# A change to a kernel

A Trainium2 kernel in Tile. Each change is traced through the code before it is run; then its result is given, and at the end why.

## The inputs

From the reference program:

~~~python
D_MODEL = 1024
BATCH = 1
SEQ = 128
DEPTH = 1
DEC_BATCH = 1
DEC_SEQ = 1024
PAST_LEN = 128
GRID_W = 64
GLA_HEADS = 4
GLA_DK = D_MODEL // 16
GLA_DV = D_MODEL // 8
GLA_LOWRANK = 16
GLA_GATE_NORM = 16.0
HGRN_HEADS = 4
HGRN_EXPAND = D_MODEL // 8
HGRN_DV = D_MODEL // 8
GLA_KW = GLA_HEADS * GLA_DK
GLA_VW = GLA_HEADS * GLA_DV
HGRN_KW = HGRN_HEADS * HGRN_EXPAND
HGRN_VW = HGRN_HEADS * HGRN_DV
IN_SIZES = (GLA_KW, GLA_KW, GLA_VW, GLA_VW, 2 * GLA_LOWRANK, HGRN_KW, 2 * HGRN_KW, HGRN_VW, HGRN_VW)
IN_WIDTH = GLA_KW * 2 + GLA_VW * 2 + 2 * GLA_LOWRANK + HGRN_KW * 3 + HGRN_VW * 2
FFN_HIDDEN = ((8 * D_MODEL // 3 + 127) // 128) * 128
CONV_W = 3
CHUNK = 16
EPS = 1e-6
kernel_name = 'hybrid_gla_hgrn2_diffusion_step'
_drawn_inputs = setup_inputs
def setup_inputs(seed: int = 0) -> dict:
    key = jax.random.key(seed)
    ks = jax.random.split(key, 24)
    n = lambda i, shape: jax.random.normal(ks[i], shape, jnp.float32)
    return {
        'x_prompt': n(0, (BATCH, SEQ, D_MODEL)),
        'x_sample': n(1, (DEC_BATCH, DEC_SEQ, D_MODEL)),
        'state_gla': 0.5 * n(2, (DEC_BATCH, DEPTH, 2, GLA_HEADS, GLA_DK, GLA_DV)),
        'state_hgrn': 0.5 * n(3, (DEC_BATCH, DEPTH, 2, HGRN_HEADS, HGRN_EXPAND, HGRN_DV)),
        'c': n(4, (DEC_BATCH, D_MODEL)),
        'c_ctx': n(5, (D_MODEL,)),
        'w_ada': 0.5 * D_MODEL ** -0.5 * n(6, (DEPTH, D_MODEL, 6 * D_MODEL)),
        'b_ada': 0.02 * n(7, (DEPTH, 6 * D_MODEL)),
        'norm1': 1.0 + 0.02 * n(8, (DEPTH, D_MODEL)),
        'norm2': 1.0 + 0.02 * n(9, (DEPTH, D_MODEL)),
        'w_in': D_MODEL ** -0.5 * n(10, (DEPTH, D_MODEL, IN_WIDTH)),
        'w_gla_up': GLA_LOWRANK ** -0.5 * n(11, (DEPTH, 2, GLA_LOWRANK, GLA_KW)),
        'b_gla': 0.1 * n(12, (DEPTH, 2, GLA_KW)),
        'hgrn_lb': 0.5 * n(13, (DEPTH + 1, 2, HGRN_KW)),
        'gla_norm': 1.0 + 0.02 * n(14, (DEPTH, GLA_DV)),
        'hgrn_norm': 1.0 + 0.02 * n(15, (DEPTH, HGRN_DV)),
        'w_out': D_MODEL ** -0.5 * n(16, (DEPTH, D_MODEL, D_MODEL)),
        'w_ffn_up': D_MODEL ** -0.5 * n(17, (DEPTH, D_MODEL, 2 * FFN_HIDDEN)),
        'ffn_conv': (CONV_W * CONV_W) ** -0.5 * n(18, (DEPTH, CONV_W, CONV_W, 2 * FFN_HIDDEN)),
        'b_ffn_conv': 0.02 * n(19, (DEPTH, 2 * FFN_HIDDEN)),
        'w_ffn_down': FFN_HIDDEN ** -0.5 * n(20, (DEPTH, FFN_HIDDEN, D_MODEL)),
        'final_norm': 1.0 + 0.02 * n(21, (D_MODEL,)),
    }
def setup_inputs(seed=0):
    import zlib
    import numpy as np
    out = dict(_drawn_inputs(seed))
    spreads = {}
    factors = {'state_gla': 8.0,
     'state_hgrn': 7.513,
     'norm2': 8.0,
     'gla_norm': 8.0,
     'hgrn_norm': 8.0,
     'b_ffn_conv': 8.0,
     'final_norm': 2.749}
    for name, (base, spread) in spreads.items():
        noise = np.random.default_rng([zlib.crc32(name.encode()), seed]).standard_normal(out[name].shape)
        drawn = base * np.exp(spread * noise) if base else spread * noise
        out[name] = __import__('jax').numpy.asarray(drawn.astype(out[name].dtype))
    for name, factor in factors.items():
        out[name] = (out[name] * factor).astype(out[name].dtype)
    return out
~~~

## The kernel

This version passes the check below. Parts that the changes do not touch are left out, as marked.

~~~python
from contextlib import ExitStack, nullcontext
from itertools import chain
import concourse.bass as bass
import concourse.tile as tile
from concourse import mybir
from concourse._compat import with_exitstack
F32 = mybir.dt.float32
F32R = mybir.dt.float32r
BF16 = mybir.dt.bfloat16
U8 = mybir.dt.uint8
AF = mybir.ActivationFunctionType
ALU = mybir.AluOpType
# ... lines 13 to 15 left out
D = 1024
NS = 1024
NT = 1152
NTILE = 9
KT = 8
BL = 384
# ... lines 22 to 40 left out
def kernel_body(ctx: ExitStack, tc: tile.TileContext, ins, outs, stop=None):
    nc = tc.nc
    y_prompt, y_sample, new_gla, new_hgrn = outs
    def pool(stack, name, bufs, space=None, side=None):
        kw = {} if space is None else {"space": space}
        if side is not None:
# ... lines 47 to 79 left out
    slots = {"w": [wpa], "raw": [rawp], "n": 0, "fixed": None, "raws": [], "hold": False, "held": []}
    def turn(key):
        slots["n"] += 1
        return slots[key][slots["n"] // 2 % len(slots[key])]
    def next_raw():
        slots["raws"].append(slots["raws"].pop(0))
        return slots["raws"][-1]
    def load_w(srcs, shape, eng, high=nc.scalar):
        if slots["fixed"]:
            raw = next_raw()
            hi, lo = slots["fixed"].pop(0)
            slots["fixed"].append((hi, lo))
        else:
            wp = turn("w")
            raw = turn("raw").tile([P] + shape, F32, name="raw", tag="raw")
# ... lines 95 to 105 left out
        if slots["hold"]:
            slots["held"].append(split)
# ... lines 108 to 113 left out
    def reload_w_out(f):
        slots["n"] += 1
# ... lines 116 to 141 left out
    def seq_cols(c):
        seq.append((1, lambda: w_cols(w_in, c, nc.gpsimd)))
    def seq_wide(c):
        seq.append((2, lambda: w_wide(w_in, [c], nc.gpsimd)))
    stored = set()
    def seq_w_out(*fs):
        for f in fs:
            stored.add(len(seq))
            seq.append((1, lambda f=f: split_w_out(f)))
# ... lines 151 to 172 left out
    def held_cols():
        slots["hold"] = True
        w = w_cols(w_in, 3616 + 3 * P, nc.gpsimd)
        slots["hold"] = False
        return w
    seq.append((1, held_cols))
    n_in = len(seq)
    for f in (0, 1, 2, 7):
        seq.append((1, lambda f=f: reload_w_out(f)))
    seq.append((1, lambda: reload_w_out(0)))
# ... lines 183 to 214 left out
    def seq_product(p):
        for j in range(NPAIR):
            seq.append((1, lambda j=j: load_pair(p, j)))
    for p in (1, 2, 6):
        seq_product(p)
    seq.append((0, lambda: split_prompt()))
    for f in range(NHID):
        seq.append((1, lambda f=f: w_rows(w_down, f, nc.vector)))
    for p in (7, 5, 4, 3):
        seq_product(p)
    pos = {"used": 0, "issued": 0, "got": [], "end": n_in + 3, "slots": 3}
    def prefetch_w(limit=99):
        slots = 0
        k = pos["used"]
        while k < pos["end"] and slots + seq[k][0] <= min(limit, pos["slots"]):
            slots += seq[k][0]
            if k >= pos["issued"]:
                pos["got"].append(seq[k][1]())
                pos["issued"] = k + 1
            k += 1
    def next_w():
        prefetch_w()
        while pos["used"] in stored:
            pos["used"] += 1
            prefetch_w()
        pos["used"] += 1
        return pos["got"][pos["used"] - 1]
    def next_ws(n):
        prefetch_w()
        pos["used"] += n
        return pos["got"][pos["used"] - n : pos["used"]]
# ... lines 246 to 305 left out
    col = {}
    for nm, ap, n in (
# ... lines 308 to 312 left out
        ("hgrn_norm", ins["hgrn_norm"], 1),
        ("conv_b", ins["b_ffn_conv"].rearrange("o (k p) -> (o k) p", p=P), 44),
    ):
        nc.scalar.dma_start(vrow[r : r + n, :], ap)
        col[nm] = r
# ... lines 318 to 323 left out
    def rstd_of(sq_pool, x, tag, junk=None):
        if junk is None:
# ... lines 326 to 345 left out
    for i in range(2):
        ps = (ps_a, ps_mm)[i].tile([2 * 32, 512], F32, name="ada", tag=("ada", "mm")[i])
        psA.append(ps)
# ... lines 349 to 370 left out
    prefetch_w(1)
    for t in (3, 4, 5, 0, 1, 2):
        load_x(t)
        if t == 5:
            prefetch_w(2)
# ... lines 376 to 380 left out
    def ada_first(i):
# ... lines 382 to 386 left out
        for v in range(2):
            nc.vector.scalar_tensor_tensor(
# ... lines 389 to 391 left out
                vcol[:, col["norm1"] + 4 * i : col["norm1"] + 4 * i + 4],
# ... lines 393 to 397 left out
    l0 = vcol[:, col["lb"] : col["lb"] + 8]
    l1 = vcol[:, col["lb"] + 8 : col["lb"] + 16]
# ... lines 400 to 409 left out
    def modulate(g, xns, s, b, hi, lo, psum, tpool, lo_eng, each=None, t_act=(), kts=range(KT)):
        for kt in kts:
# ... lines 412 to 416 left out
            parts = [(0, BL, 1)] if g < 2 else [(0, 2 * P, 1), (2 * P, BL, 0)]
            for c0, c1, v in parts:
# ... lines 419 to 427 left out
            for (c0, c1, hp_), (_, _, lp_) in zip(h_, l_):
                nc.scalar.activation(hp_, t[:, c0:c1], AF.Copy)
                split_lo(lo_eng[kt % len(lo_eng)], lp_, t[:, c0:c1], hp_)
            if each is not None:
# ... lines 432 to 450 left out
    for g in (2, 1, 0):
# ... lines 452 to 457 left out
        def lr_part(kt, t):
            parts_lr.append((kt, t))
# ... lines 460 to 462 left out
            while parts_lr:
                kt, t = parts_lr.pop()
                j = kt % 4
                with tc.issue_after(last.ins) if last is not None else nullcontext():
# ... lines 467 to 484 left out
                ((ps_o, "o"), (ps_lv, "lv")),
                tp,
                (nc.vector,) if g == 2 and i == 0 else (nc.gpsimd, nc.vector),
                lr_part,
                (1, 3, 5) if g == 2 else (2, 5),
                range(4 * i, 4 * i + 4),
            )
        lrs = tp.tile([P, BL], F32, name="lrs", tag="lrs", bufs=1)
        nc.scalar.activation(lrs, plr, AF.Copy)
        nc.scalar.dma_start(scr_lr[g], lrs)
        if g == 2:
            wq = next_w()
            first_q[2] = evac(proj_d(wq, 2), "qj", 0.125)
            wk = next_w()
        elif g == 1:
            first_k[2] = evac(proj_d(wk, 2), "kj")
            first_q[1] = evac(proj_d(wq, 1), "qj", 0.125)
        else:
            first_k[1] = evac(proj_d(wk, 1), "kj")
            first_q[0] = evac(proj_d(wq, 0), "qj", 0.125)
            first_k[0] = evac(proj_d(wk, 0), "kj")
    mraw = wap_.tile([P, 7, P], F32, name="mraw", tag="wa")
    nc.sync.dma_start(mraw, ins["masks"])
    nc.vector.tensor_copy(masks, mraw)
    for j in range(0, P, LB):
        nc.vector.tensor_copy(low_masks[j : j + LB], mraw[j : j + LB, 0:NLOW, j : j + LB])
    es0.close()
    s2 = const.tile([P, KT, 2], F32, name="s2")
    b2 = const.tile([P, KT, 2], F32, name="b2")
    gate1, conv_c, last_head, w_late, again = {}, [], [], {}, {}
    vp = pool(es1, "v", 4)
    fbp = pool(es1, "fb", 2)
    kp = pool(es1, "k", 2)
    ktp = pool(es1, "kt", 2)
    mp = pool(es1, "m15", 3)
    stp = pool(es1, "stt", 23)
    qp = pool(es1, "q", 5)
    sp = pool(es1, "s", 8)
    op_ = pool(es1, "on", 3)
    sm = pool(es1, "small", 4)
    BN = [slice(b * BL, (b + 1) * BL) for b in range(3)]
    ORDER = (2, 1, 0)
    T_ORDER = (6, 7, 8, 3, 4, 5, 0, 1, 2)
    def proj_d_steps(w, b, done):
        hi, lo = w
        ps = ps_mm.tile([P, BL], F32, name="mm", tag="mm")
        n = 0
        for kt in range(KT):
            for a, h in ((hi, h1h), (hi, h1l), (lo, h1h)):
                anchor["fill"] = mm(ps, a[:, kt, :], h[kt][b], start=(n == 0), stop=(n == 23))
                n += 1
            if kt == KT - 1:
                done(ps)
            yield 3 * BL
    def proj_t_steps(w, t, done):
        ps = ps_mm.tile([P, 2 * P], F32, name="mm", tag="mm")
        ts_ = slice(t % 3 * P, (t % 3 + 1) * P)
        n = 0
        for kt in range(KT):
            hi, lo = w[kt // 4]
            for h, a in ((h1h, hi), (h1h, lo), (h1l, hi)):
                anchor["fill"] = mm(
                    ps, h[kt][t // 3][:, ts_], a[:, kt % 4, :], start=(n == 0), stop=(n == 23)
                )
                n += 1
            if kt == KT - 1:
                done(ps)
            yield 3 * 2 * P
    def cols_steps(into, nm, scale=1.0):
        w = next_w()
        for b in ORDER:
            def done(ps, b=b):
                into[b] = evac(ps, nm, scale)
            yield from proj_d_steps(w, b, done)
    def v_steps(into):
        w = next_w()
        vs = [vp.tile([P, NTILE, P], F32, name="v", tag="v") for _ in range(2)]
        into.extend(vs)
        for t in T_ORDER:
            def done(ps, t=t):
# ... lines 565 to 573 stand in the diff
                    anchor["sigmoid"] = nc.scalar.activation(g, ps, AF.Sigmoid)
                nc.vector.scalar_tensor_tensor(
                    g, ps, vcol[:, norm_col : norm_col + 1], g, op0=ALU.mult, op1=ALU.mult
                )
                into[b] = g
            yield from proj_d_steps(w, b, done)
    D_COLS, V_COLS = 9 * KT * BL, 3 * NTILE * KT * 2 * P
    class Group:
        pass
    groups = []
    for n in range(6):
        u = Group()
        u.gla = n < 2
        u.hd = n - 2
        u.tau = n
        u.heads = [(0, 64), (64, P)] if u.gla else [(0, P)]
        u.q, u.k, u.f, u.bb = {}, {}, {}, {}
        u.v, u.g = [], [{} for _ in u.heads]
        u.tot, u.res, u.stf, u.stb = {}, {}, {}, {}
# ... lines 593 to 599 stand in the diff
    IN_ORDER = [(half, f) for half in range(2) for f in range(7)]
    placed = []
    BEHIND = {
        "burst": {12: 3, 14: 6, 16: 9, 18: 12, 20: 16, 22: 20},
        "product": {10: 4, 11: 6, 17: 11, 18: 14, 19: 18},
        "keys": {10: 5, 16: 10, 17: 13, 18: 17},
    }
    def behind(kind, n, at):
        if n < 5 or at not in BEHIND[kind]:
            return nullcontext()
        return tc.issue_after(placed[BEHIND[kind][at]].ins)
    def fill_steps():
        early = []
        for f in range(2):
            early.append(qp.tile([P, 2, BL], F32R, name="me", tag="Q"))
            nc.sync.dma_start(early[f].bitcast(F32), scr_merged[0][0][:, f])
        es_h.close()
        late = again["late"] = pool(ctx, "late", 1, side="right")
        mh7 = late.tile([P, 3, 2, BL], F32R, name="mh7", tag="mh7")
        conv_c.append(late.tile([P, 396], F32, name="convc"))
        gate1[1] = late.tile([P, D], F32, name="gate1_1", tag="gate")
        last_head.extend(mh7[:, b] for b in range(3))
        wop = again["wo"] = pool(es_wo, "wo", 1, side="right")
        mht = pool(es_t, "mht", 3, side="right")
        mhs = pool(es_t, "mhs", 1, side="right")
        evp = pool(es_t, "ev", 2, side="right")
        for g in "BC":
            modr[g] = rawp.tile([P, 512], F32, name="modr", tag="raw")
            nc.sync.dma_start(modr[g], scr_mod[g])
        def load_merged(b, p):
            if p < 3:
                t = mht.tile([P, 2, 2, BL], F32R, name="mh", tag="mh")
                nc.sync.dma_start(t.bitcast(F32), scr_merged[p][b])
            else:
                t = mhs.tile([P, 1, 2, BL], F32R, name="mh6", tag="mh6")
                nc.sync.dma_start(t.bitcast(F32), scr_merged[p][b][:, 0:1])
            for i in range(2 if p < 3 else 1):
                assert (2 * p + i, b) in merged_done
            return t
        assert pos["issued"] == pos["used"] + 2
        ws = dict(enumerate(pos["got"][pos["used"] : pos["used"] + 2]))
        pos["used"] += 2
        ms = [None, load_merged(0, 1), load_merged(0, 2)]
        wos = {f: wop.tile([P, 2, D], F32R, name="wo", tag=f"wo{f}") for f in (3, 5, 4, 6)}
        for f in (3, 5, 4):
            held = nc.sync.dma_start(wos[f].bitcast(F32), scr_wo[f])
        with tc.issue_after(held.ins):
            ws[2] = next_w()
        nc.sync.dma_start(wos[6].bitcast(F32), scr_wo[6])
        ms.append(load_merged(0, 3))
        ws.update({f: (t[:, 0, :], t[:, 1, :]) for f, t in wos.items()})
        ada_cols("B", (2, 3), b2)
        ada_cols("C", (0, 1), s2)
        for v in range(2):
            nc.vector.scalar_tensor_tensor(
                s2[:, :, v], s2[:, :, v], one_c[:, 0:1], vcol[:, col["norm2"] : col["norm2"] + 8], op0=ALU.add, op1=ALU.mult
            )
        gate = gate1[1]
        for j in range(2):
            rr = 32 * j + 1
            nc.sync.dma_start(gate[:, j * 512 : (j + 1) * 512], scr_mod["B"][rr : rr + 1, :].to_broadcast([P, 512]))
        for b in range(2):
            if b == 1:
                ms = [load_merged(b, p) for p in range(4)]
            for i in range(3):
                t = 3 * b + i
                xs = flat(vp.tile([P, NTILE, P], F32, name="v", tag="v"))
                nc.sync.dma_start(xs[:, 0:D], x_src(t))
                ts_ = slice(i * P, (i + 1) * P)
                pss = {}
                order = {0: FIRST, 2: LAST}.get(t, IN_ORDER)
                first = {f for half, f in order if (half, f) == next(x for x in order if x[0] == half)}.pop()
                for half, f in order:
                    cs = slice(half * 512, (half + 1) * 512)
                    if f == first:
                        pss[half] = ps_mm.tile([P, 512], F32, name="mm", tag="mm")
                    ps = pss[half]
                    for n, (a, wi) in enumerate(((0, 0), (0, 1), (1, 0))):
                        lhs = early[f][:, a, ts_] if b == 0 and f < 2 else ms[f // 2][:, f % 2, a, ts_]
                        anchor["fill"] = mm(ps, lhs, ws[f][wi][:, cs], start=(f == first and n == 0), stop=(f == 6 and n == 2))
                    placed.append(anchor["fill"])
                    if f == 6:
                        e = evp.tile([P, 512], F32, name="ev", tag="ev")
                        nc.vector.tensor_tensor(e, ps, gate[:, cs], op=ALU.mult)
                        nc.vector.tensor_tensor(e, e, xs[:, cs], op=ALU.add)
                        nc.gpsimd.dma_start(scr_pre[t][:, cs], e)
                    yield 3 * 512
                if t == 0:
                    cv = ins["ffn_conv"].rearrange("o a b (k p) -> (o a b k) p", p=P)
                    cr = flat(vp.tile([P, NTILE, P], F32, name="v", tag="v"))
                    nc.sync.dma_start(
                        cr[0:99, 0:512].rearrange("r (i p) -> r i p", i=4), cv.rearrange("(i r) p -> r i p", i=4)
                    )
                if t == 2:
                    pt = ps_a.tile([P, 512], F32, name="ada", tag="ada").rearrange("p (j n) -> p j n", j=4)
                    for j in range(4):
                        nc.tensor.transpose(pt[:, j, 0:99], cr[0:99, j * P : (j + 1) * P], ident[0:99, 0:99])
                    nc.vector.tensor_copy(conv_c[0].rearrange("p (j n) -> p j n", j=4), pt[:, :, 0:99])
                if t == 4:
                    pos["end"] = n_in + 4
                    w_late.update({f: ws[f] for f in range(1, 7)})
                    w_late[7] = next_w()
    FILL_COLS = 12 * 21 * 512
    REST_COLS = FILL_COLS // 3
    parts = [(v_steps, (groups[0].v,), V_COLS)]
    pairs = {}
    def part_cols(into, nm, scale=1.0):
        parts.append((cols_steps, (into, nm, scale), D_COLS))
    def part_v(into):
        parts.append((v_steps, (into,), V_COLS))
    def part_g(n):
        u = groups[n]
        for i in range(len(u.heads)):
            parts.append((g_steps, (u.g[i], col["gla_norm" if u.gla else "hgrn_norm"]), D_COLS))
    part_cols(groups[1].q, "qj", 0.125)
    part_cols(groups[1].k, "kj")
    part_v(groups[1].v)
    for n in range(2, 6):
        part_g(n - 2)
        m = groups[n]
        for into, nm in ((m.f, "fj"), (m.bb, "bj"), (m.q, "qj")):
            part_cols(into, nm)
# ... lines 722 to 729 stand in the diff
            yield from fn(*args)
    GOALS = [0] + [c * D_COLS for c in (5.5, 11.5, 18.1, 23.7, 28.6)] + [30 * D_COLS + FILL_COLS - REST_COLS]
    wupp = pool(es1, "wup", 1)
    def start_group(u):
        if u.gla:
            u.wup = wupp.tile([P, 2, P], F32, name="wup4", tag="wup")
            nc.sync.dma_start(u.wup, ins["w_gla_up_pad"][u.tau])
            src = [
                ins["state_gla"][0, 0, d, 2 * u.tau : 2 * u.tau + 2].rearrange("h k v -> (h k) v") for d in range(2)
            ]
            u.new = lambda d: new_gla[0, 0, d, 2 * u.tau : 2 * u.tau + 2].rearrange("h k v -> (h k) v")
        else:
            src = [ins["state_hgrn"][0, 0, d, u.hd] for d in range(2)]
            u.new = lambda d: new_hgrn[0, 0, d, u.hd]
        for d, st, c in ((0, u.stf, 0), (1, u.stb, 7)):
            st[c] = stp.tile([P, P], F32, name="st", tag="st")
            nc.sync.dma_start(st[c], src[d])
    def gates(u, b):
        fb = fbp.tile([P, 2, BL], F32, name="fb", tag="fb")
        k = kp.tile([P, 2, BL], F32, name="k", tag="k")
        if u.gla:
            lrs = op_.tile([P, BL], F32, name="lr", tag="on")
            nc.sync.dma_start(lrs, scr_lr[b])
            pss, bcs = [], []
            for d in range(2):
                ps = ps_o.tile([P, BL], F32, name="o", tag="o")
                mm(ps, u.wup[:, d, :], lrs, start=True, stop=True)
                bc = vcol[:, col["b_gla"] + 2 * d + u.tau : col["b_gla"] + 2 * d + u.tau + 1]
                first = nc.scalar.activation(k[:, d, :], ps, AF.Abs, bias=bc)
                pss.append(ps)
                bcs.append(bc)
            with tc.issue_after(first.ins), after("sigmoid"):
                ld = nc.scalar.preload_act_table_set("natural_log_exp_and_others")
            with tc.issue_after(ld.ins):
                for d in range(2):
                    a = k[:, d, :]
                    f = fb[:, 1 - d, :]
                    nc.scalar.activation(a, a, AF.Exp, scale=-1.0)
                    nc.scalar.activation(a, a, AF.Ln, bias=one_c[:, 0:1])
                    nc.vector.tensor_scalar(f, pss[d], bcs[d], 0.0, op0=ALU.add, op1=ALU.min)
                    nc.vector.tensor_tensor(f, f, a, op=ALU.subtract)
                    anchor["exp"] = nc.scalar.activation(f, f, AF.Exp, scale=1.0 / 16.0)
            nc.scalar.activation(k[:, 0, :], u.k[b], AF.Copy)
            nc.vector.tensor_copy(k[:, 1, :], u.k[b])
            return fb, k, u.k[b]
        for i, src in ((1, u.f[b]), (0, u.bb[b])):
            dd = 0 if i == 1 else 1
            oc = om_c[:, 4 * dd + u.hd : 4 * dd + u.hd + 1]
            lc = lb_c[:, 4 * dd + u.hd : 4 * dd + u.hd + 1]
            with after("exp"):
                nc.scalar.activation(fb[:, i, :], src, AF.Sigmoid)
                nc.scalar.activation(k[:, dd, :], src, AF.Sigmoid, scale=-1.0)
            nc.vector.tensor_scalar(fb[:, i, :], fb[:, i, :], oc, lc, op0=ALU.mult, op1=ALU.add)
            nc.vector.tensor_scalar(k[:, dd, :], k[:, dd, :], oc, None, op0=ALU.mult)
        k0 = flat(sp.tile([P, 3, P], F32, name="k0", tag="S"))
        nc.gpsimd.tensor_tensor(k0, k[:, 0, :], k[:, 1, :], op=ALU.add)
        return fb, k, k0
    def levels(u, b, fb, k, k0):
        q = u.q[b]
        Q = qp.tile([P, 2, BL], F32, name="Q", tag="Q")
        Qf_, kf_, ff_ = flat(Q), flat(k), flat(fb)
        nc.vector.tensor_tensor(Q, fb, q.unsqueeze(1).to_broadcast([P, 2, BL]), op=ALU.mult)
        S = [sp.tile([P, 3, P], F32, name="S", tag="S") for _ in u.heads]
        SL = [S_[:, :, 0:LB] for S_ in S]
        u.res[b] = (S, Q)
        def halves(lev):
            return 1 << lev, BL >> (lev + 1)
        def mixed(src, lev):
            h, NB = halves(lev)
            t = mp.tile([P, BL], F32, name="m15", tag="m15")
            nc.scalar.activation(
                aps(t, 0, [[2 * h, NB], [h, 2], [1, h]]), aps(src, 0, [[2 * h, NB], [BL + h, 2], [1, h]]), AF.Copy
            )
            return t
        def update(lev):
            h, NB = halves(lev)
            mix = [[BL + h, 2], [2 * h, NB], [1, h]]
            qm = aps(Qf_, 0, mix)
            nc.vector.tensor_tensor(qm, qm, aps(ff_, 2 * h - 1, [[BL - h, 2], [2 * h, NB], [0, h]]), op=ALU.mult)
            km = aps(kf_, 0, mix)
# ... lines 810 to 814 left out
        def queries(lev, src, i, j, r0, r1):
            c = i * P + j * LB
            if lev < NLOW:
                h = 1 << max(lev, 0)
                if src is not Q:
# ... lines 820 to 824 left out
            return (src[r0:r1, o] if src is Q else src[r0:r1])[:, c : c + w]
        def burst(*parts):
            widths = [LB << max(lev - NLOW, 0) for lev, _, _ in parts]
            pss = [ps_lv.tile([P, 3 * sum(widths)], F32, name="lv", tag="lv") for _ in u.heads]
            strips, at = [], 0
            for w in widths:
                strips.append([ps[:, at : at + 3 * w].rearrange("p (i n) -> p i n", i=3) for ps in pss])
                at += 3 * w
            last = anchor.get("paced")
            with tc.high_priority(offset=BURST_AHEAD):
                for (lev, keys, src), got in zip(parts[::-1], strips[::-1]):
                    for i in range(3):
                        for j in range(P // LB):
                            js = slice(j * LB, (j + 1) * LB)
                            for ps, (r0, r1) in zip(got, u.heads):
                                with tc.issue_after(last.ins) if last is not None else nullcontext():
# ... lines 841 to 849 left out
        def keep(lev, strip):
            for S_, SL_, ps in zip(S, SL, strip):
# ... lines 852 to 863 left out
        for SL_, ps in zip(SL, diag):
# ... lines 865 to 867 left out
        yield last
        for lev in (1, 3, 5):
# ... lines 870 to 872 left out
            yield last
# ... lines 874 to 877 left out
            if lev == 3:
                for S_, SL_ in zip(S, SL):
# ... lines 880 to 885 left out
            yield last
        yield last
    def state_steps(u, b, k):
        tl = u.tot[b]
        for i in (2, 1, 0):
            c = 3 * b + i
            need = [d for d in range(2) if not (d == 0 and c == 7) and not (d == 1 and c == 0)]
            yield "keys", 0
# ... lines 894 to 900 left out
            if u is groups[5] and c in (3, 1):
                anchor["kept", c] = kept
            yield "product", 0
            for d in need:
                for v, (r0, r1) in zip(u.v, u.heads):
# ... lines 906 to 930 left out
    def out_first(u, i, b):
        r0, r1 = u.heads[i]
        S, Q = u.res[b][0][i], u.res[b][1]
# ... lines 934 to 943 left out
    def out_norm(u, po):
        on = (pjp if u is groups[5] else op_).tile([P, 3, P], F32, name="on", tag="pj" if u is groups[5] else "on")
# ... lines 946 to 953 left out
    def out_inter(u, b):
        Q = u.res[b][1]
        pos_ = [ps_o.tile([P, 3, P], F32, name="o", tag="o") for _ in u.heads]
        for j in range(2 if b == 2 else 3):
            c = 3 * b + j
            for d, st in ((1, u.stf[c]), (0, u.stb[c])):
                for po, (r0, r1) in zip(pos_, u.heads):
# ... lines 961 to 969 left out
    def out_scores(u, b, pos_):
        for S_, v, po in zip(u.res[b][0], u.v, pos_):
# ... lines 972 to 977 left out
    def out_second(u, i, b, on):
# ... lines 979 to 983 left out
        if u is groups[5]:
# ... lines 985 to 987 left out
        if u is groups[2] or u is groups[4]:
# ... lines 989 to 998 left out
    def out_steps(u):
        if u.gla:
            for b, (first, second) in enumerate(((7, 9), (10, 12), (15, 17)) if u.tau == 0 else ((9, 11), (12, 14), (15, 17))):
                yield "half", first
                pos_ = out_inter(u, b)
                yield "full", first
                ons = out_scores(u, b, pos_)
                for i, on in enumerate(ons):
                    yield "full", second
                    out_second(u, i, b, on)
            return
        before = None
        for b in range(3):
            yield "full", 3 + b
            on = out_first(u, 0, b)
            if before is not None:
                yield "full", 4 + b
                out_second(*before)
            before = (u, 0, b, on)
        yield "full", 7
        out_second(*before)
    class Steps:
# ... lines 1021 to 1023 left out
        def step(self, kind, slot=99):
            if self.next is None or self.next[0] != kind or self.next[1] > slot:
# ... lines 1026 to 1028 left out
        def drain(self):
            while self.next is not None:
# ... lines 1031 to 1033 left out
    ada_open = []
    def ada_load(spare=False):
        if ada_todo:
            g, kt, half = ada_todo.pop(0)
            if spare:
                piece = flat(vp.tile([P, NTILE, P], F32, name="v", tag="v"))[:, 0:1024]
                piece = piece.rearrange("p (j n) -> p j n", j=4)
            else:
                piece = rawp.tile([P, 4, 256], F32, name="raw", tag="raw")
            n0 = "ABC".index(g) * 2048
            src = w_ada[kt * P : (kt + 1) * P, n0 : n0 + 2048].rearrange("p (j h n) -> p h j n", j=4, h=2)
            nc.sync.dma_start(piece, src[:, half])
            ada_open.append((g, kt, half, piece))
    def ada_product():
        if not ada_open:
            return
        g, kt, half, piece = ada_open.pop(0)
        if kt == 0 and half == 0:
            ada_ps[g] = ps_a.tile([P, 512], F32, name="ada", tag="ada")
        for j in range(4):
            mm(
                ada_ps[g][32 * j : 32 * j + 32, half * 256 : (half + 1) * 256],
                cT[:, kt, :],
                piece[:, j, :],
                start=(kt == 0 and half == 0),
                stop=(kt == KT - 1 and half == 1),
                skip_group_check=True,
            )
        if kt == KT - 1 and half == 1:
            modr[g] = rawp.tile([P, 512], F32, name="modr", tag="raw")
            load_bias("ABC".index(g), g)
            nc.vector.tensor_tensor(modr[g], ada_ps[g], modr[g], op=ALU.add)
            nc.gpsimd.dma_start(scr_mod[g], modr[g])
    def drain(it):
        for _ in it:
            pass
    steps, streamed = all_steps(), 0
    def stream(goal, after):
        nonlocal streamed
        while streamed < goal:
            with tc.issue_after(after.ins) if after is not None else nullcontext():
                got = next(steps, None)
            if got is None:
                return
            streamed += got
    none = Steps(iter(()))
    states, outs_, ready = none, none, None
    for n, u in enumerate(groups):
        if not u.gla:
            u.v = [u.vpair[u.hd % 2]]
        if n == 0:
            start_group(u)
            ready = gates(u, 2)
        if n == 5:
            anchor.pop("paced")
        for bi, b in enumerate(ORDER):
            fb, k, k0 = ready
            lv = levels(u, b, fb, k, k0)
            for slot in range(8):
                at = 8 * bi + slot
                if n == 5 and at in BEHIND["burst"]:
                    anchor["paced"] = placed[BEHIND["burst"][at]]
                last = anchor["mm"] = next(lv)
                if (2, 0, 6) <= (n, bi, slot) < (5, 0, 0) and slot % 2 == 0:
                    with tc.issue_after(last.ins):
                        with tc.high_priority(offset=BURST_AHEAD):
                            ada_product()
                        ada_load(spare=(n, bi) >= (2, 2))
                with tc.issue_after(last.ins):
                    outs_.step("half", at)
                    with behind("product", n, at):
                        states.step("product")
                if slot == 5 and (b > 0 or n < 5):
                    if b > 0:
                        ready = gates(u, b - 1)
                    else:
                        start_group(groups[n + 1])
                        ready = gates(groups[n + 1], 2)
                for part in range(2):
                    with tc.issue_after(last.ins):
# ... lines 1114 to 1122 stand in the diff
                    goal = GOALS[n] + (GOALS[n + 1] - GOALS[n]) * (16 * bi + 2 * slot + part + 1) / 48
                    stream(goal, None if n == bi == 0 else anchor["mm"] if n == 5 else last)
                    if n < 5 and slot % 2 == 0 and part == 1:
                        anchor["paced"] = anchor["fill"]
            drain(lv)
            states.drain()
            states = Steps(state_steps(u, b, k))
        outs_.drain()
        outs_ = Steps(out_steps(u))
    tail = 0
    for it in (states, outs_):
        while it.next is not None:
            it.step(it.next[0])
            tail += 1
            stream(GOALS[6] + min(REST_COLS * tail / 13, REST_COLS - 2 * 3 * 512), anchor["mm"])
    with tc.issue_after(anchor["turned"].ins):
        drain(steps)
    while ada_todo or ada_open:
        ada_load()
        ada_product()
    ran = {}
    def run(eng, fn):
        if ran.get("free"):
            return fn()
        with tc.issue_after(ran[eng].ins) if eng in ran else nullcontext():
            ran[eng] = fn()
    UP0 = ("11", "12", "21", "22", "s1", "s2", "s4", "s3")
    def prepare_up():
        r = {}
        for row in (1, 2):
            t = rawp.tile([P, 2, 512], F32, name="up0", tag="raw")
            for half in range(2):
                nm = f"{row}{half + 1}"
                r[nm] = t[:, half]
                c0 = (row - 1) * HID
                nc.sync.dma_start(
                    r[nm].rearrange("p (k c) -> p k c", k=4),
                    w_up[half * 512 : (half + 1) * 512, c0 : c0 + P].rearrange("(k p) c -> p k c", p=P),
                )
        def split(nm, place, keep):
            hi = fbp.tile([P, 512], F32R, name="up_hi", tag="fb")
            lo = fbp.tile([P, 512], F32R, name="up_lo", tag="fb") if keep else r[place].bitcast(F32R)
            run("act", lambda: nc.scalar.activation(hi, r[place], AF.Copy))
            run("dve", lambda: split_lo(nc.vector, lo, r[place], hi))
            for i, t in enumerate((hi, lo)):
                nc.gpsimd.dma_start(scr_up[i][:, UP0.index(nm)], t.bitcast(F32))
        def in_place(to, a, b, op):
            run("dve", lambda: nc.vector.tensor_tensor(r[to], r[a], r[b], op=op))
        split("22", "22", True)
        split("21", "21", True)
        in_place("22", "21", "22", ALU.add)
        with after(("kept", 3)):
            split("11", "11", True)
        in_place("21", "11", "21", ALU.subtract)
        split("s3", "21", False)
        in_place("11", "22", "11", ALU.subtract)
        split("s1", "22", False)
        split("12", "12", True)
        in_place("12", "12", "11", ALU.subtract)
        split("s2", "11", False)
        with after(("kept", 1)):
            split("s4", "12", False)
    prepare_up()
    es1.close()
    es_t.close()
    modr.clear()
    es_ps1.close()
    wpb = {"h": pool(es_w, "wh2", 1), "l": pool(es_w, "wl2", 1)}
    slots["w"] = [wpb]
    pos.update(end=n_out, slots=2)
    es_ps2 = ExitStack()
    ps_u = pool(es_ps2, "ps_u", 3, PSUM)
    ps_p = pool(es_ps2, "ps_p", 2, PSUM)
    es_e = ExitStack()
    acce = pool(es_e, "acce", 1, side="right")
    accs = {i: acce.tile([P, NT], F32, name=f"acc{i}") for i in (0, 2)}
    es_h2 = ExitStack()
    HB = {"h": {}, "l": {}}
    h2a = pool(es_h2, "h2a", 1, side="right")
    for nm in ("b11", "b21"):
# ... lines 1203 to 1208 left out
    w_late[0] = next_w()
# ... lines 1210 to 1226 left out
    def scaled(kt, v, dst, src, on_act=None):
        if kt % 2 if on_act is None else on_act:
# ... lines 1229 to 1346 left out
        for at in range(n0, n1):
# ... lines 1348 to 1439 left out
    def in_wo(nm, fs):
        for x, f in zip("hl", fs):
# ... lines 1442 to 1494 left out
    def next_slots(now, before22):
        for x in range(4):
            r2, r1 = [now["s1"], before22], [now["s4"], now["21"]]
            new = dict(zip(("21", "22"), r2 if x % 2 == 0 else r2[::-1]))
            new.update(zip(("11", "12"), r1 if x < 2 else r1[::-1]))
            if (new["21"] < new["11"]) == (new["22"] < new["12"]):
                new.update(s1=now["11"], s4=now["s2"], s2=now["12"], s3=now["s3"])
                yield new
    def free_slot(plan):
        return plan[-2]["22"] if len(plan) > 1 else 1
    def last_pairs(plan):
        u = plan[-1]
        free = (set(range(9)) - set(u.values())).pop()
        return [sorted(x) for x in ((u["s1"], free), (u["s4"], u["21"]), (u["11"], u["s2"]), (u["12"], u["s3"]))]
    def plan_slots(plan):
        if len(plan) == NHID:
            return plan if all(b == a + 1 for a, b in last_pairs(plan)) else None
        for new in next_slots(plan[-1], free_slot(plan)):
            got = plan_slots(plan + [new])
            if got:
                return got
    SLOT = plan_slots([dict(zip(("21", "22", "11", "12", "s1", "s4", "s2", "s3"), (6, 7, 4, 0, 3, 8, 2, 5)))])
# ... lines 1517 to 1530 left out
    def split_parts(c, names):
# ... lines 1532 to 1534 left out
        first = {"11": 0, "12": 0, "21": 2, "22": 2, "s1": 0, "s4": 1, "s2": 1, "s3": 3}[names[0]]
        raw = flat(t[:, first : first + len(ss)]) if len(ss) == 2 else flat(at(c, names[0]))
# ... lines 1537 to 1610 left out
        return eng.tensor_tensor(at(1, to), at(1, a), at(1, b), op=op)
# ... lines 1612 to 1616 left out
    second = {}
    def second_hi(*names):
        hi, second[names] = split_parts(1, names)
        run("act", hi)
    def second_lo(*names, eng="pool"):
        run(eng, lambda: second[names](nc.vector if eng == "dve" else nc.gpsimd))
# ... lines 1623 to 1640 left out
    def conv_tiles(c):
        if c < 2:
            ab = (2 * c, 2 * c + 1)
        elif c % 2 == 0:
            ab = (used[c - 2][1], used[c - 1][1])
        else:
            ab = (used[c - 3][0], used[c - 2][0])
        used.append(ab)
        return accs[ab[0]], accs[ab[1]]
    used = []
# ... lines 1651 to 1664 left out
    def sum_copy(i, src):
        sums_todo.append(lambda: nc.gpsimd.dma_start(sums[i], src))
    def sum_add(i, src):
        for q in range(0, P, 32):
            qs = slice(q, q + 32)
            sums_todo.append(lambda qs=qs: nc.gpsimd.dma_start(sums[i][qs], src[qs], accum_op=ALU.add))
# ... lines 1671 to 1681 left out
    def conv_middle(u, ch, acc, ra=0, rb=NROW):
        bc = vcol[:, col["conv_b"] + ch : col["conv_b"] + ch + 1]
# ... lines 1684 to 1708 left out
    def prompt_middle(pp, ch, acc):
        bc = vcol[:, col["conv_b"] + ch : col["conv_b"] + ch + 1]
# ... lines 1711 to 1851 left out
    def second_gate(c):
# ... lines 1853 to 1860 left out
        if sums_todo and c > 0:
            with tc.issue_after(last.ins):
                sums_todo.pop(0)()
        if c % 2 == 1:
            token_sums(c // 2)
    def second_half(c):
        anchor["second"] = second_conv(c)
# ... lines 1868 to 1870 left out
    for c in range(NHID + 1):
# ... lines 1872 to 1875 left out
        if c == 0:
            u[0].append(ps_u.tile([P, NS], F32, name="u", tag="u"))
# ... lines 1878 to 1916 left out
        if c > 0:
# ... lines 1918 to 1920 left out
            u[c].append(ps_u.tile([P, NS], F32, name="u", tag="u"))
# ... lines 1922 to 1958 left out
        else:
            with after("second") if c < 3 else nullcontext():
                nc.vector.tensor_tensor(F[:, 0:512], F[:, 0:512], copies["p1"], op=ALU.add)
                last = nc.vector.tensor_tensor(F[:, 512:NS], F[:, 512:NS], copies["u2"], op=ALU.add)
            if c < 3:
# ... lines 1964 to 1967 left out
                anchor["second"] = last
# ... lines 1969 to 2003 left out
        if c > 0 and c not in FIXED:
            with after("second") if c < 3 else nullcontext():
# ... lines 2006 to 2020 left out
    slots["fixed"] = [tuple(flat(W[k][:, a : a + 2]) for k in "hl") for a, _ in last_pairs(SLOT)]
    slots["fixed"] += [tuple(wpc.tile([P, D], F32R, name=f"w{k}{i}") for k in "hl") for i in range(3)]
    slots["raws"] = [flat(t[:, 2 * i : 2 * i + 2]) for t in (ra, sr) for i in range(2)]
    slots["raws"] += [wpc.tile([P, D], F32, name=f"raw{i}") for i in range(2)]
    pos.update(end=len(seq), slots=6)
# ... lines 2026 to 2064 left out
    def square(t, half, cs=None, to=None):
        fs = cs or HF[half]
        to = half if to is None else to
        junk = ep.tile([P, 512], BF16, name="junk2", tag="junk2")[:, 0 : fs.stop - fs.start]
        nc.scalar.activation(junk, ys[t][:, fs], AF.Square, accum_out=sq[t][:, to : to + 1])
    def finish_root(t, first, parts=None):
        q = sq[t]
        nc.vector.tensor_scalar(q[:, 2:3], q[:, first : first + 1], 1.0 / D, EPS, op0=ALU.mult, op1=ALU.add)
        for i in parts or (1 - first,):
            nc.vector.scalar_tensor_tensor(q[:, 2:3], q[:, i : i + 1], 1.0 / D, q[:, 2:3], op0=ALU.mult, op1=ALU.add)
        nc.gpsimd.tensor_tensor(q[:, 3:4], q[:, 2:3], mhalf[:, 0:1], op=ALU.pow)
        nc.scalar.activation(ys[t][:, HF[first]], ys[t][:, HF[first]], AF.Copy, scale=q[:, 3:4])
    def finish_rest(t, first):
        y, q, last = ys[t], sq[t], 1 - first
# ... lines 2079 to 2082 left out
    def finish(t, first):
        finish_root(t, first)
        finish_rest(t, first)
# ... lines 2086 to 2090 left out
    def product(banks, start, stop, done, tail=0, head=0, beside={}, last=None):
        for js in ([tuple(range(head))] if head else []) + [(j,) for j in range(head, NPAIR - tail)] + ([tuple(range(NPAIR - tail, NPAIR))] if tail else []):
            ws = [next_w() for _ in js] if len(js) == 1 else next_ws(len(js))
            if js[0] in beside:
                beside[js[0]]()
            for i in range(4):
                ts_ = slice(i * P, (i + 1) * P)
                cols = pieces if last and i == 3 and js[-1] == NPAIR - 1 else (slice(0, 512),)
                for cs in cols:
                    for j, w in zip(js, ws):
# ... lines 2101 to 2114 left out
    def copy_bank(into, nm):
        def done(i):
            into[i] = cp.tile([P, 512], F32, name=nm, tag=nm)
            nc.scalar.activation(into[i], xb[i], AF.Copy)
# ... lines 2119 to 2126 left out
    def with_copy(t, half, src, into, op):
        def done(i):
            e = ep.tile([P, 512], F32, name="e", tag="e")
            nc.vector.tensor_tensor(e, src[i], into[i], op=op)
# ... lines 2131 to 2138 left out
    next_w()
    yb = bank(ps_c, "yb")
    for c in range(NHID):
        hi, lo = next_w()
# ... lines 2143 to 2168 left out
    def last_piece(i, cs):
# ... lines 2170 to 2172 left out
        if cs.start:
            with tc.issue_after(added.ins):
                finish_rest(i - 1, 0)
            finish_root(i, 0, parts=(1, 4))
            finish_rest(i, 0)
    product(yb, False, True, first_tokens, tail=5, last=last_piece)
_INS = [
    "x_prompt", "x_sample", "state_gla", "state_hgrn", "c", "c_ctx", "w_ada", "b_ada", "norm1", "norm2",
    "w_in", "w_gla_up", "b_gla", "hgrn_lb", "gla_norm", "hgrn_norm", "w_out", "w_ffn_up", "ffn_conv",
# ... lines 2182 to 2212 left out
def kernel(**inputs):
    import numpy as np
    import concourse.bacc as bacc
    from concourse.bass_utils import run_bass_kernel_spmd as run
# ... lines 2217 to 2219 left out
    arrays["w_gla_up_pad"] = _laid_out(arrays.pop("w_gla_up"))
# ... lines 2221 to 2223 left out
~~~

## The check

Each version is built for the chip and then run in the instruction-level simulator with its race detector on. The run must end, and the outputs must be finite and agree with the reference within bounds. A version can fail by a data race, a semaphore race, a deadlock, NaN or inf, wrong values, a read of memory that it has not written, or a refusal by the build. The simulator fills memory that was never written with NaN and refuses most reads of bytes that still belong to an earlier tile. Tile gives a tile its slot at its first write; tiles of one tag take their slots in the order in which the code first writes them, while other ready work may be reordered; a deadlock over slots is found when the kernel is built.

## Change 1, to the kernel above

~~~diff
--- before.py
+++ after.py
@@ -565,9 +565,21 @@
                 for i in range(2):
                     nc.scalar.activation(vs[i][:, t, :], ps[:, i * P : (i + 1) * P], AF.Copy)
             yield from proj_t_steps(w, t, done)
-    def g_steps(into, norm_col):
-        w = next_w()
-        for b in range(3):
+    def held_splits():
+        while slots["held"]:
+            slots["held"].pop(0)()
+    def last_gates(first, second, norm_col):
+        ws = [next_w(), pos["got"][pos["used"]]]
+        pos["used"] += 1
+        held_splits()
+        for b in (1, 0, 2):
+            for w, into in zip(ws, (first, second)):
+                yield from g_steps(into, norm_col, w, (b,))
+                if b == 2 and into is first:
+                    prefetch_w(2)
+    def g_steps(into, norm_col, w=None, blocks=range(3)):
+        w = w or next_w()
+        for b in blocks:
             def done(ps, b=b):
                 g = new_pj("g")
                 with after("exp"):
@@ -593,7 +605,7 @@
         groups.append(u)
     groups[0].q, groups[0].k = first_q, first_k
     es_wo, es_t = ExitStack(), ExitStack()
-    F_ORDER = (0, 1, 3, 5, 4, 2, 6)
+    F_ORDER = (0, 3, 5, 4, 1, 2, 6)
     FIRST = [(half, f) for f in F_ORDER[:5] for half in range(2)] + [(half, f) for half in range(2) for f in F_ORDER[5:]]
     LAST = [(half, f) for p in ((2, 3), (4, 5)) for half in range(2) for f in p]
     LAST += [(half, f) for half in range(2) for f in (0, 1, 6)]
@@ -722,8 +734,7 @@
         if n % 2 == 0:
             m.vpair = groups[n + 1].vpair = []
             part_v(m.vpair)
-    part_g(4)
-    part_g(5)
+    parts.append((last_gates, (groups[4].g[0], groups[5].g[0], col["hgrn_norm"]), 2 * D_COLS))
     parts.append((fill_steps, (), FILL_COLS))
     def all_steps():
         for fn, args, _ in parts:
@@ -1114,9 +1125,6 @@
                         if part == 0:
                             with behind("keys", n, at):
                                 states.step("keys")
-                            if n == 5:
-                                while slots["held"]:
-                                    slots["held"].pop(0)()
                         outs_.step("full", at)
                         if part == 1:
                             outs_.step("full", at)
~~~

### Trace

1. The hunks in order.
   - Hunk 1 adds `held_splits` and `last_gates`, and gives `g_steps` the arguments `w=None, blocks=range(3)`. It touches `pos["used"]`, `pos["got"]`, the held weight tiles, the `pj` tiles of `new_pj("g")` and the `ps_mm` tag `mm`.
   - Hunk 2 moves f=1 in `F_ORDER` from second to fifth place. It touches `FIRST`, and so the order of `placed` for t=0.
   - Hunk 3 replaces `part_g(4)` and `part_g(5)` by one part of `2 * D_COLS`.
   - Hunk 4 removes the pop of `slots["held"]` from the n == 5 loop.

2. Where does the stream reach `last_gates`? D_COLS = 9·8·384 = 27648 and V_COLS = 3·9·8·512 / 2 = 55296 = 2 D. The parts before it sum in D to: v0 2, q1, k1 and v1 4 (6 so far), n=2 7 (13), n=3 5 (18), n=4 6 (24), n=5 4 (28). GOALS[4] is 23.7 and GOALS[5] is 28.6, so 28.0 falls at about 42 of 48 in group 4, slot 20 or 21. The generator therefore pops the held split in group 4, earlier than the removed lines did (first slot of n=5, past 28.6). No reader loses its writer through hunk 4, provided step 3 holds.

3. Are the two weights the right ones? `held_cols` is at index n_in-1, with the weights of group 5's gate (`3616 + 3 * P`). With group 4's gate at n_in-2, `next_w()` runs `prefetch_w()` with three slots: n_in-2, n_in-1, n_in. So `issued` = n_in+1 and `got` holds index n_in-1 when `pos["got"][pos["used"]]` reads it, after `used` became n_in-1. Then `pos["used"] += 1` gives n_in. A stored entry between the two would upset this; the lines filling that part of `seq` are left out. `held_cols` returns `w`, and `proj_d_steps` unpacks `hi, lo = w`, so `w or next_w()` sees a non-empty pair and calls nothing.

4. Who writes the held hi and lo before the first matmul on them? `held_splits()` stands ahead of the loop, so the split is recorded before block 1 of group 5 reads it, and Tile orders the read after the write. The raw tile is freed earlier than before, so the `raw` tag, which `ada_load` also uses, is under no more pressure.

5. Do the weight slots form a cycle? With the three of `pos["slots"]`, group 5's q, group 4's gate and `reload_w_out(0)` come first, and the held pair's first write comes after that reload in code order, as it did before. It takes the slot of group 5's q, whose last matmul is already recorded. The reload of f=1 formerly came with group 5's `next_w`, after all of gate 4's matmuls. Now the blocks run g4 b1, g5 b1, g4 b0, g5 b0, g4 b2, then `prefetch_w(2)`, then g5 b2. At that call k = n_in costs 1 and k = n_in+1 costs 2, within the limit of 2, and the next would be 3. Only n_in+1 is issued, after gate 4's last read. It waits on earlier work only, so no cycle follows.

6. Does `assert pos["issued"] == pos["used"] + 2` hold in `fill_steps`? `issued` = n_in+2 and `used` = n_in, so it does. `ws` then takes reloads 0 and 1, and `ws[2] = next_w()` issues n_in+2 into the slot gate 5 leaves. That matches the end of `n_in + 3`.

7. Are group 4's gates made before `out_second` uses them? Each block adds D/3. During n=5 the goals run from 28.6 to 30 + 3.11 = 33.11, about 0.094 D per part.
   - Group 4 b1 is complete at 28.33, before n=5.
   - b0 is the third product, complete at 29.0: part index 4, slot 1. Its step is `"full", 4`.
   - b2 is the fifth, complete at 29.67: index 11, slot 5. Its step is `"full", 7`.
   
   All three entries of `into` exist in time. Group 5's end at 30.0, index 15, and are used in the tail.

8. Could the interleaving exhaust `pj`? One gate tile is first written per D/3 before and after, so the count at any point of the stream is the same. No group 4 gate is released before slot 4 in either order, and b0 and b1 precede their releases in both. Later `on` tiles of group 5 come after all six. The demand is unchanged at each point.

9. PSUM: each `proj_d_steps` opens one `mm` tile of 384 fp32 (1536 bytes, one bank), runs 24 matmuls with `start` on the first, and `done` reads it before the next block opens. Interleaving is by whole blocks, each in an `mm` tile of its own, so no two open groups share a bank. The Trainium skill's PSUM page says a second starting matmul in one bank and quadrant would clear the first group's bits; here each accumulation is whole before the next tile of this kind.

10. The new `FIRST`: f = 0, 3, 5, 4, 1, each over both halves, then 2 and 6 for each half. `first` is still 0 for each half, so the start flag stays with the first matmul, and `f == 6` still ends each half. All seven f appear once per half. Operands: f=3 uses `ms[1]`, f=5 and 4 use `ms[2]`, and f=1 uses `early[1]` with reload 1; all are loaded ahead of the loop.

11. Do the pacing edges turn into a cycle? `placed[3]` is now f=3, and `placed[4]` and `placed[5]` are f=5, where they were f=1 and f=3. These need merged tiles of block 0, which the retained assertion on `merged_done` requires to be recorded before the loop, and `wo` tiles in space the `h1` reads leave, ending with gate 5's last matmul. All of that precedes the fill in the stream. Existence: at slot 12 the goal is about 30.85, 0.85 D or 15 products in, more than index 3; at slot 10 it is about 30.47, 8 products, more than 4 and 5. The total streamed is still 30 D before the fill.

12. The forecast weighs these. Nothing printed fails: assertion, slot order, gate timing and flags all close. The riskiest access is the late reload of f=1 into gate 4's slot, closed by `if b == 2 and into is first: prefetch_w(2)` standing after gate 4's last product and by f=1 moving back in `F_ORDER`. The remaining doubt is the hidden part of `seq` and the hidden pool sizes. A pass is expected.

Verdict before the run: it passes the check (chance of passing: 82 in 100).

### Result

The version passed the check.

## Why change 1 passed

A near version deadlocked:

~~~text
DeadlockException: Deadlock detected!
Tile wh_8259 (needed by I-8270, InstActivation from kernel.py::104) is waiting for a slot of tag 'wh' (without tag= or offset=, a tile's tag is its name) of pool 'wh' (bufs=3); all of that tag's slots are held by wh_8253, wh_8262, wh_8266.
Tile k_9069 (needed by I-9071, InstActivation from kernel.py::789) is waiting for a slot of tag 'k' (without tag= or offset=, a tile's tag is its name) of pool 'k' (bufs=2); all of that tag's slots are held by k_8241, k_8644.
Tile up0_9690 (needed by I-9691, InstDMACopy from kernel.py::1163) is waiting for a slot of tag 'raw' of pool 'raw' (bufs=2); all of that tag's slots are held by raw_8258, up0_9687.
[cut]
~~~

From that version to this one:

~~~diff
--- before.py
+++ after.py
@@ -570,9 +570,12 @@
             slots["held"].pop(0)()
     def last_gates(first, second, norm_col):
-        ws = [next_w(), next_w()]
+        ws = [next_w(), pos["got"][pos["used"]]]
+        pos["used"] += 1
         held_splits()
         for b in (1, 0, 2):
             for w, into in zip(ws, (first, second)):
                 yield from g_steps(into, norm_col, w, (b,))
+                if b == 2 and into is first:
+                    prefetch_w(2)
     def g_steps(into, norm_col, w=None, blocks=range(3)):
         w = w or next_w()
~~~

The tight place is the order of first writes in tag `wh`, which has three slots. The held pair gets its tile in `held_cols`, but its first write comes only when `held_splits()` runs the kept `split`. Every weight tile first written earlier is placed ahead of it.

The near version took both weights with `next_w()`. With `used` at n_in-1, the second call's `prefetch_w()` also issued index n_in+1, the reload of f=1, before `held_splits()`. The message shows `wh_8259`, needed by the activation I-8270, waiting while `wh_8253`, `wh_8262` and `wh_8266` hold all the slots. By call order these are likely group 4's gate and the reloads of f=0 and f=1; the message does not name them. Neither reload is read before the fill. The gate's slot frees after its last block, behind group 5's first block, which needs the held pair. That closes the cycle; the waits on `k` and `raw` are likely downstream.

Here `pos["got"][pos["used"]]` takes the pair already issued without a prefetch, so only group 4's gate and the reload of f=0 come ahead of the split, and the third slot is left to it. `prefetch_w(2)` issues the reload only after group 4's block 2. The deciding rule, slots given at first write in code order, comes from the checker as described; the bufs count comes from the message.

On a chip. No chip run of this version is shown, and a pass in the simulator leaves that open.

The trace in hindsight. Step 5 decided it: it placed the held pair before the f=1 reload and that reload after group 4's last read. It did not spell out that a second prefetch before `held_splits()` would reverse them. Step 7 is false where it says of block 0 "Its step is `"full", 4`": `out_second(*before)` for block 0 follows `yield "full", 4 + b` with b = 1, so the slot is 5. The gate is ready in slot 1 either way. Steps 5, 8 and 11 rested partly on left-out lines: whose slot the held pair takes (nothing printed shows that it is that of group 5's q), when `pj` tiles are released, and what space the `wo` tiles reuse. The pass settles that none of them deadlocks in the build; it also settles step 3's doubt about a stored entry between the two gates.

To carry over. When a consumer of a deferred first write is moved, list which tiles of that tag every prefetching call issues before the deferred write, and check that the slots left do not depend on its reader.
